# A change to a kernel

A Trainium2 kernel in raw Bass. Each change is traced through the code before it is run; then its result is given, and at the end why.

## The inputs

From the reference program:

~~~python
D_MODEL = 1024
BATCH = 1
SEQ = 256
DEPTH = 1
PLE_DIM = 256
HEAD_DIM = 64
NSA_HEADS = 8
NSA_KV_GROUPS = 2
NSA_GROUP_SIZE = NSA_HEADS // NSA_KV_GROUPS
NSA_CMP_LEN = 32
NSA_CMP_STRIDE = 16
NSA_SLC_BLOCK = 64
NSA_SLC_TOPK = 16
NSA_LOCAL_BLOCKS = 2
NSA_WINDOW = 512
DSA_HEADS = 8
IDX_HEADS = 8
IDX_DIM = 32
DSA_TOPK_MAX = 256
Q_BLOCK = 128
REL_BUCKETS = 32
REL_MAX_EXACT = 16
REL_MAX_DIST = 128
N_EXPERTS = 32
TOP_K = 4
D_FF = 1024
SWIGLU_LIMIT = 7.0
SWIGLU_ALPHA = 1.702
MOE_ROWS = 256
EPS = 1e-6
NEG_INF = -1e30
NSA_W = NSA_HEADS * HEAD_DIM
DSA_W = DSA_HEADS * HEAD_DIM
IN_SPLITS = (NSA_W, 6 * NSA_KV_GROUPS * HEAD_DIM, 3 * NSA_HEADS, DSA_W, DSA_W, DSA_W,
             IDX_HEADS * IDX_DIM, IDX_DIM, IDX_HEADS, D_MODEL, D_MODEL)
D_IN = sum(IN_SPLITS)
kernel_name = "hybrid_nsa_dsa_moe_block"
_drawn_inputs = setup_inputs
def setup_inputs(seed: int = 0) -> dict:
    key = jax.random.key(seed)
    ks = jax.random.split(key, 32)
    f32 = jnp.float32
    def nrm(k, shape, fan_in):
        return jax.random.normal(k, shape, f32) * (fan_in ** -0.5)
    def gain(k, shape):
        return 1.0 + 0.1 * jax.random.normal(k, shape, f32)
    L, dh = DEPTH, HEAD_DIM
    return {
        "x": jax.random.normal(ks[0], (BATCH, SEQ, D_MODEL), f32),
        "p": jax.random.normal(ks[1], (DEPTH, BATCH, SEQ, PLE_DIM), f32),
        "w_in": nrm(ks[2], (L, D_MODEL, D_IN), D_MODEL),
        "g_mix": gain(ks[3], (L, D_MODEL)),
        "g_q_nsa": gain(ks[4], (L, dh)),
        "g_k_nsa": gain(ks[5], (L, dh)),
        "g_q_dsa": gain(ks[6], (L, dh)),
        "g_k_dsa": gain(ks[7], (L, dh)),
        "pe_ck": 0.5 * jax.random.normal(ks[8], (L, NSA_CMP_LEN, dh), f32),
        "w_ck1": nrm(ks[9], (L, NSA_CMP_LEN, dh, dh), NSA_CMP_LEN * dh),
        "w_ck2": nrm(ks[10], (L, dh, dh), dh),
        "pe_cv": 0.5 * jax.random.normal(ks[11], (L, NSA_CMP_LEN, dh), f32),
        "w_cv1": nrm(ks[12], (L, NSA_CMP_LEN, dh, dh), NSA_CMP_LEN * dh),
        "w_cv2": nrm(ks[13], (L, dh, dh), dh),
        "w_branch_a": nrm(ks[14], (L, NSA_W, D_MODEL), NSA_W),
        "w_branch_b": nrm(ks[15], (L, DSA_W, D_MODEL), DSA_W),
        "w_out": nrm(ks[16], (L, D_MODEL, D_MODEL), D_MODEL),
        "rel_bias": 0.5 * jax.random.normal(ks[17], (REL_BUCKETS, NSA_HEADS + DSA_HEADS), f32),
        "g_ffn": gain(ks[18], (L, D_MODEL)),
        "w_router": nrm(ks[19], (L, D_MODEL, N_EXPERTS), D_MODEL),
        "b_router": 0.01 * jax.random.normal(ks[20], (L, N_EXPERTS), f32),
        "w_e1": nrm(ks[21], (L, N_EXPERTS, D_MODEL, 2 * D_FF), D_MODEL),
        "b_e1": 0.01 * jax.random.normal(ks[22], (L, N_EXPERTS, 2 * D_FF), f32),
        "w_e2": nrm(ks[23], (L, N_EXPERTS, D_FF, D_MODEL), D_FF),
        "b_e2": 0.01 * jax.random.normal(ks[24], (L, N_EXPERTS, D_MODEL), f32),
        "g_ple": gain(ks[25], (L, D_MODEL)),
        "w_ple": nrm(ks[26], (L, PLE_DIM, D_MODEL), PLE_DIM),
        "w_ple_gate": nrm(ks[27], (L, D_MODEL, D_MODEL), D_MODEL),
    }
def setup_inputs(seed=0):
    import zlib
    import numpy as np
    out = dict(_drawn_inputs(seed))
    spreads = {}
    factors = {'b_router': 2.967, 'b_e1': 8.0, 'b_e2': 8.0, 'g_ple': 3.34}
    for name, (base, spread) in spreads.items():
        noise = np.random.default_rng([zlib.crc32(name.encode()), seed]).standard_normal(out[name].shape)
        drawn = base * np.exp(spread * noise) if base else spread * noise
        out[name] = __import__('jax').numpy.asarray(drawn.astype(out[name].dtype))
    for name, factor in factors.items():
        out[name] = (out[name] * factor).astype(out[name].dtype)
    return out
~~~

## The kernel

This version passes the check below. Parts that the changes do not touch are left out, as marked.

~~~python
import math
from contextlib import ExitStack
import numpy as np
import concourse.bass as bass
from concourse import mybir
F32 = mybir.dt.float32
BF16 = mybir.dt.bfloat16
I32 = mybir.dt.int32
ALU = mybir.AluOpType
ACT = mybir.ActivationFunctionType
AX = mybir.AxisListType
P = 128
SEQ, DM = 256, 1024
TT = SEQ // P
KT = DM // P
DH, HEADS, GROUPS, HPG = 64, 8, 2, 4
CMP_LEN, CMP_STRIDE = 32, 16
NCMP = (SEQ - CMP_LEN) // CMP_STRIDE + 1
CMP_SEEN = [(P * (t + 1) - CMP_LEN) // CMP_STRIDE + 1 for t in range(TT)]
IH, ID = 8, 32
KEEP = 64
BUCKETS, MAX_EXACT, MAX_DIST = 32, 16, 128
NE, TOPK, DFF = 32, 4, 1024
LIMIT, ALPHA = 7.0, 1.702
EPS = 1e-6
NEG = -1e30
BLOCKED, TAKEN = -3e38, -3.4e38
PLE = 256
SLOTS = 64
ROUNDS = SEQ // SLOTS
PIECES = 6
PLE_AFTER = 12
NS = 9
PLE_AT = PLE_AFTER * PIECES
REST_SLOTS = [0, 1, 2, 3, 6, 7]
UP = 4
RUN = 2
RUN2 = 4
O_NQ, O_KV, O_NG, O_DQ, O_DK, O_DV, O_IQ, O_IK, O_IW, O_GA = 0, 512, 1280, 1304, 1816, 2328, 2840, 3096, 3128, 3136
ZW = O_GA
CHUNKS = [(O_IQ, O_GA - O_IQ), (O_DQ, 512), (O_DK, 512), (O_NQ, 512), (O_KV, 512), (O_KV + 512, O_DQ - O_KV - 512),
          (O_DV, 512), (O_GA, 512), (O_GA + 512, 512), (O_GA + 1024, 512), (O_GA + 1536, 512)]
NZ = len(CHUNKS)
C_IX, C_DQ, C_DK, C_NQ, C_N1, C_N2, C_DV, C_G = range(8)
ORDER = ["T:G", "T:X0", "T:X1", "T:X2", "T:X3", "Z0", "ER", "Z1", "T:IX0", "T:IX1", "Z2", "I", "T:DQ0", "T:DQ1", "Z3",
         "T:DK0", "T:DK1", "Z4", "T:NQ0", "T:NQ1", "Z5", "Z6", "T:K0", "T:K1", "T:R0", "T:R1", "T:PE"]
UNITS = [("dsa", t, j) for t in (0, 1) for j in range(4)] + [(b, t, j) for t in (0, 1) for j in range(4) for b in ("slc", "win")]
NU = len(UNITS)
STEPS = NU + 4
STAGE_AT = {1: "HID", 5: "CMPKV", 7: "T:KC", 8: "T:CS"}
HIDDEN_AT, KEYS_AT, NORMED_AT, C_SOFT = 3, 5, 6, 9
C_AFTER = 8
TJOBS = [x for x in ORDER if x.startswith("T:")]
for _u in range(STEPS):
    if STAGE_AT.get(_u, "").startswith("T:"):
        TJOBS.append(STAGE_AT[_u])
    if 3 <= _u < NU + 3:
        TJOBS += [f"U{_u - 3}"] + (["T:C0", "T:C1"] if _u - 3 == C_AFTER else [])
NT = len(TJOBS)
LATE = [(c, t, k) for c in range(C_G, NZ) for t in range(TT) for k in range(KT)]
LATE_OF = []
for _u in range(STEPS):
    _n = 3 if _u < 16 else 1 if _u < NU else 2
    LATE_OF.append(LATE[:_n])
    LATE = LATE[_n:]
assert not LATE
WBUF = [0, 1, 2, 0, 1, 2, 0, 1, 0, 2, 3]
NITEM = 16
GATED = [(0, 0, 512), (0, 512, 512), (1, 0, 512), (1, 512, 256), (1, 768, 256)]
def item_of(u):
    return u if u < 8 else 8 + (u - 8) // 2
def block_kernel(nc, io, out):
    ctx = ExitStack()
    with ctx:
        def sb(name, words):
            return ctx.enter_context(nc.sbuf_tensor(name, [P, words], F32))
        def sem(name):
            return ctx.enter_context(nc.semaphore(name))
# ... lines 79 to 85 left out
        ps = [ctx.enter_context(nc.psum_tensor(f"ps{b}", [P, 512], F32)) for b in range(8)]
        class Take:
            def __init__(self, t, at=0):
                self.t, self.at = t, at
            def __call__(self, *shape, parts=P, dt=F32):
                n = int(np.prod(shape))
                words = n if dt != BF16 else (n + 1) // 2
# ... lines 93 to 102 left out
        def bc(ap, n):
            return ap.unsqueeze(len(ap.shape)).to_broadcast(list(ap.shape) + [n])
        def bm(ap, n):
            s = list(ap.shape)
            return ap.unsqueeze(1).to_broadcast([s[0], n] + s[1:])
# ... lines 108 to 123 left out
        S = m(TT, SLOTS, dt=BF16)
# ... lines 125 to 137 left out
        PT = w(2, 4, P)
# ... lines 139 to 167 left out
        L = ring[:, 22528:24576].rearrange("p (b h s) -> p b h s", b=4, h=2)
        hTv = hT[:, :].rearrange("p (k t) -> p k t", k=KT)
        x = xres[:, :].rearrange("p (t d) -> p t d", t=TT)
        gates = gat[:, :].rearrange("p (t n) -> p t n", t=TT)
        oTv = oT[:, :].rearrange("p (m j t) -> p m j t", m=2, j=4)
        wa = wbuf[:, 0:4096].rearrange("p (j n) -> p j n", j=4)
        wb = wbuf[:, 4096:8192].rearrange("p (j n) -> p j n", j=4)
        wo = wbuf[:, 8192:16384].rearrange("p (k n) -> p k n", k=KT)
        merged, mtmp = xn, sq
# ... lines 177 to 196 left out
        ERW = 384
        er_dram = nc.dram_tensor("rel_rows", [16, ERW], F32).ap()
        er_rep = nc.dram_tensor("rel_rows_repeated", [16, P, ERW], F32).ap()
# ... lines 200 to 204 left out
        gates_ready, zeroed, x_sq, x_rs, t_ps, t_ev, z_ps, z_ev = (
            sem(n) for n in ("gates_ready", "zeroed", "x_sq", "x_rs", "t_ps", "t_ev", "z_ps", "z_ev"))
# ... lines 207 to 215 left out
        pr_ps, pr_used, mg_ready, wo_ps, x2_ready, f_sq, f_rs = (
            sem(n) for n in ("pr_ps", "pr_used", "mg_ready", "wo_ps", "x2_ready", "f_sq", "f_rs"))
# ... lines 218 to 220 left out
        dve_ch, pool_ch, act_ch = sem("dve_chain"), sem("pool_chain"), sem("act_chain")
        class Chain:
            def __init__(self, eng, s):
                self.eng, self.s, self.n = eng, s, 0
            def __call__(self, ins):
                self.n += 1
                ins.then_inc(self.s, 1)
                self.eng.wait_ge(self.s, self.n)
        NORMS = [("dq", O_DQ, 8, 2, DH ** -0.5), ("dk", O_DK, 8, 3, 1.0), ("nq", O_NQ, 8, 0, DH ** -0.5),
                 ("ks", O_KV + 256, 2, 1, 1.0), ("kw", O_KV + 512, 2, 1, 1.0)]
        NORM_CHUNK = [C_DQ, C_DK, C_NQ, C_N1, C_N2]
        def expert_sems(tag):
            names = ("pieces_used", "s_ready", "sel_ready", "xe_ps", "xe_ready", "gc_ready", "lin_ready", "glu_ready", "sig_ready",
                     "act_ready", "at_ps", "at_ready", "wst_ps", "ws_ready", "wst_ready", "out_ready")
            return {n: sem(f"{n}_{tag}") for n in names}
# ... lines 236 to 240 left out
        def position(n):
            return n if n < PLE_AT else n + 1
        def place(g, j, i, late):
            at = PIECES * j + i + late
            first_uses = 1 - (late and at % NS == PLE_AT % NS)
            return at % NS, g * 32 + 16 * (at // NS + first_uses)
        def load(eng, e, i, at, signal):
            if i < UP:
                eng.dma_start(slots[at].rearrange("p (r n) -> p r n", r=RUN), w1[e, i]).then_inc(signal, 16)
            else:
                eng.dma_start(slots[at].rearrange("p (r n) -> p r n", r=RUN2), w2[e, i - UP]).then_inc(signal, 16)
        def load_first(eng, n):
            eng_slot = position(n) % NS
            load(eng, n // PIECES, n % PIECES, eng_slot, piece[eng_slot])
        def rows_of(k):
            at = (k // RUN) * RUN * P + k % RUN
            return slice(at, at + RUN * P - RUN + 1, RUN)
# ... lines 258 to 261 left out
            def gather(start=False):
                for k in range(KT):
                    if start and k % 4 == 0:
                        te.wait_ge(hp_ready, 3 + k // 4)
                    for t in range(TT):
                        for q in range(3):
                            l = mm(O[:, k * SLOTS:(k + 1) * SLOTS], hp[:, q, t, rows_of(k)], S[:, t, :],
                                   start=t == 0 and q == 0, stop=t == TT - 1 and q == 2)
                l.then_inc(s["xe_ps"], 1)
            def scatter(start=False):
                for t in range(TT):
                    for n in range(2):
                        h = slice(n * SLOTS, (n + 1) * SLOTS)
                        l = mm(ps[4 + 2 * t + n][:, :], wST[h, t * P:(t + 1) * P], oe[h, :], start=start, stop=False, skip_group_check=True)
                return l
# ... lines 277 to 326 left out
                def three(g, late, start=False):
                    for j in range(3):
                        visit(g * 3 + j, lambda i: place(g, j, i, late), start=start and j == 0)
# ... lines 330 to 362 left out
        def ple_act(sc):
            sc.wait_ge(pt_ps, 1)
            nc.scalar.copy(pT, ps[3][:, :].rearrange("p (k t) -> p k t", k=2)).then_inc(pt_ev, 1)
            for i in range(4):
                sc.wait_ge(pl_ps, i + 1)
                nc.scalar.copy(pl[:, i // 2, (i % 2) * 512:(i % 2 + 1) * 512], ps[(0, 1, 3, 0)[i]][:, :]).then_inc(pl_ev, 1)
# ... lines 369 to 373 left out
            def visit(it):
                sc.wait_ge(s["gc_ready"], it + 1)
                nc.scalar.activation(sg, gc, ACT.Sigmoid, scale=ALPHA).then_inc(s["sig_ready"], 1)
                sc.wait_ge(s["wst_ps"], it + (1 + a["pre"]))
                nc.scalar.copy(wST, ps[3][:, 0:TT * P]).then_inc(s["wst_ready"], 1)
                sc.wait_ge(s["at_ps"], it + 1)
                nc.scalar.copy(actT.rearrange("p j t -> p (j t)"), ps[3][:, :]).then_inc(s["at_ready"], 1)
                sc.wait_ge(s["pieces_used"], it * PIECES + PIECES)
                nc.scalar.copy(oe, ps[2][:, :]).then_inc(s["out_ready"], 1)
# ... lines 383 to 391 left out
        def expert_dve(ve, a):
            s, col, d = a["s"], a["col"], nc.vector
            i1 = iota1[:, 0, :]
            def one_hot(c):
                for t in range(TT):
                    l = d.tensor_scalar(S[:, t, :], i1, rank[:, t, c], None, ALU.is_equal)
                l.then_inc(s["s_ready"], 1)
            def pick(e):
                d.tensor_copy(sel, idmod[0:96, e].to_broadcast([96, SLOTS])).then_inc(s["sel_ready"], 1)
            def take_rows():
                d.tensor_tensor(xeT, ps[2][:, :].rearrange("p (k c) -> p k c", k=KT), bc(gT[:, 16:24], SLOTS), ALU.mult).then_inc(s["xe_ready"], 1)
# ... lines 403 to 413 left out
            with ve.Fori(0, a["visits"]) as it:
# ... lines 415 to 423 left out
                ve.wait_ge(s["lin_ready"], it + 1)
                d.scalar_tensor_tensor(lin, lin, 1.0, gc, ALU.add, ALU.mult).then_inc(s["glu_ready"], 1)
                ve.wait_ge(s["glu_ready"], it + 1)
                ve.wait_ge(s["sig_ready"], it + 1)
# ... lines 428 to 433 left out
        def largest(eng):
            eng.wait_ge(ranks_taken, 1)
            return eng.value_load(cmaxi[0:1, 0:1], min_val=0, max_val=SEQ)
        with nc.Block() as block:
            @block.sync
            def _(sp):
                sp.dma_start(x[:, :, :], io["x"][0].rearrange("(t p) d -> p t d", p=P)).then_inc(ld_x, 16)
                w_in = io["w_in"][0].rearrange("(k p) n -> p k n", p=P)
                for c, (o, n) in enumerate(CHUNKS):
# ... lines 443 to 445 left out
                    if before:
                        sp.wait_ge(z_ps, 2 * (before[-1] + 1))
                    if WBUF[c] == 3:
                        sp.wait_ge(h_ps, 1)
# ... lines 450 to 463 left out
                    if c == 2:
                        for a, name in enumerate(("w_ck1", "w_cv1")):
                            sp.dma_start(wck1[:, a], io[name][0].rearrange("(l q) d e -> (q d) l e", q=2)).then_inc(ld_ck, 16)
                sp.wait_ge(z_ps, 2 * (NZ - 2))
                for g in range(2):
                    sp.dma_start(wa[g * DH:(g + 1) * DH], io["w_branch_a"][0].rearrange("(g j d) n -> g d j n", g=2, j=4)[g]).then_inc(ld_wab, 16)
                sp.dma_start(wb[:, :, :], io["w_branch_b"][0].rearrange("(j p) n -> p j n", p=P)).then_inc(ld_wab, 16)
                sp.wait_ge(z_ps, 2 * NZ)
                sp.dma_start(wo[:, :, :], io["w_out"][0].rearrange("(k p) n -> p k n", p=P)).then_inc(ld_wo, 16)
                sp.wait_ge(o_ev, NITEM)
                for n in range(5):
# ... lines 475 to 515 left out
            def _(pool):
# ... lines 517 to 528 left out
                def rsqrt(dst, src, scale, done):
                    ch(g.tensor_scalar(dst, src, scale, EPS, ALU.mult, ALU.add))
                    n = src.shape
                    e = half[0:n[0], 0:int(np.prod(n[1:]))]
                    if len(n) == 3:
                        e = e.rearrange("p (a b) -> p a b", a=n[1])
                    g.tensor_tensor(dst, dst, e, ALU.pow).then_inc(done, 1)
# ... lines 536 to 560 left out
                pool.wait_ge(selm_ready, 2)
                pool.wait_ge(t_ps, TJOBS.index("T:R1") + 1)
                for u in range(8):
                    _, t, j = UNITS[u]
# ... lines 565 to 568 left out
                    g.tensor_tensor(Bd[u % 2][:, :, 0:n], bias[:, 8 + 2 * j:10 + 2 * j, o:o + n], bm(selm[:, t, 0:n], 2),
                                    ALU.add).then_inc(bd_ready, 1)
                    if u == 7:
                        pool.wait_ge(n_var, 6)
# ... lines 573 to 582 left out
                pool.wait_ge(p_sq, 1)
                g.tensor_scalar(rs, ssx, 1.0 / DM, EPS, ALU.mult, ALU.add).then_inc(p_rs, 1)
                pool.wait_ge(p_rs, 1)
                g.tensor_tensor(rs, rs, half[:, 0:2], ALU.pow).then_inc(p_rs, 1)
            @block.scalar
            def _(sc):
# ... lines 589 to 593 left out
                sc.dma_start(gffn, io["g_ffn"][0].rearrange("(q c) -> q c", c=RUN * P)).then_inc(ld_const, 16)
                def tjob(name):
                    n = TJOBS.index(name)
                    b = ps[4 + n % 2]
                    sc.wait_ge(t_ps, n + 1)
                    t = int(name[-1]) if name[-1].isdigit() else 0
                    tc = slice(t * P, (t + 1) * P)
                    kind = name[2:].rstrip("0123456789")
                    if kind == "G":
                        a.copy(gT, b[:, 0:24]).then_inc(t_ev, 1)
                        sc.wait_ge(t_ev, n + 1)
                    elif kind == "X":
                        for i in range(2):
                            k = 2 * t + i
                            l = a.activation(hTv[:, k, :], b[:, i * SEQ:(i + 1) * SEQ], ACT.Copy, scale=gT[:, k:k + 1])
                        l.then_inc(t_ev, 1)
                    elif kind == "IX":
                        sc.wait_ge(zeroed, 2)
                        a.copy(iqT[:, :, tc], b[:, 0:2 * P].rearrange("p (a t) -> p a t", a=2))
                        for i in range(4):
                            l = a.copy(ikZ[32 * i:32 * i + 32, i, tc], b[32 * i:32 * i + 32, 2 * P:3 * P])
                        l.then_inc(t_ev, 1)
                    elif kind in ("DQ", "NQ"):
                        q = qdT if kind == "DQ" else qaT
                        a.copy(q[:, :, tc], b[:, :].rearrange("p (j t) -> p j t", j=4)).then_inc(t_ev, 1)
                    elif kind == "DK":
                        v4 = b[:, :].rearrange("p (j t) -> p j t", j=4)
                        a.copy(kZd[0:DH, :, 0, tc], v4[0:DH])
                        a.copy(kZd[DH:P, :, 1, tc], v4[DH:P]).then_inc(t_ev, 1)
                    elif kind == "K":
                        for i, kz in enumerate((kZs, kZw)):
                            for g in range(2):
                                l = a.copy(kz[g * DH:(g + 1) * DH, g, tc], b[g * DH:(g + 1) * DH, i * P:(i + 1) * P])
                        l.then_inc(t_ev, 1)
                    elif kind == "R":
                        a.copy(rawT[:, :, :, tc], b[:, :].rearrange("p (a g t) -> p a g t", a=2, g=2)).then_inc(t_ev, 1)
                    elif kind == "PE":
                        a.copy(peT, b[:, 0:32].rearrange("p (a l) -> p a l", a=2)).then_inc(t_ev, 1)
                    elif kind == "KC":
                        for g in range(2):
                            l = a.copy(kcZ[g * DH:(g + 1) * DH, g, 0:NCMP], b[g * DH:(g + 1) * DH, 0:NCMP])
                        l.then_inc(t_ev, 1)
                    elif kind == "CS":
                        a.copy(csb, b[:, 0:2 * P].rearrange("p (t n) -> p t n", t=TT)).then_inc(t_ev, 1)
                    elif kind == "C":
                        a.copy(PcT[:, t], b[:, 0:2 * P].rearrange("p (a t) -> p a t", a=2)).then_inc(t_ev, 1)
                def stage_act(stage):
                    if stage.startswith("T:"):
                        tjob(stage)
                    elif stage == "HID":
                        sc.wait_ge(h_ps, 1)
                        a.activation(hsg, ps[7][0:DH, 0:60].rearrange("p (a n) -> p a n", a=2), ACT.Exp, scale=-1.0).then_inc(h_exp, 1)
                    elif stage == "CMPKV":
                        sc.wait_ge(kc_copied, 1)
                        sc.wait_ge(zeroed, 1)
                        for g in range(2):
                            for j in range(4):
                                l = a.copy(V4[32 * j:32 * j + 32, g, j, :], ps[6][32 * j:32 * j + 32, (2 + g) * DH:(3 + g) * DH])
                        l.then_inc(v4_ready, 1)
                for stage in ORDER:
                    if stage.startswith("T:"):
                        tjob(stage)
                    elif stage == "ER":
                        sc.wait_ge(er_ps, 1)
                        a.copy(erow, ps[6][0:16, 0:384]).then_inc(er_sb, 1)
                    elif stage[0] == "Z":
                        c = int(stage[1:])
                        o, n = CHUNKS[c]
                        for t in range(TT):
                            sc.wait_ge(z_ps, 2 * c + t + 1)
                            src = ps[2 * (c % 2) + t][:, 0:n]
                            if c == 0 and t == 0:
                                sc.wait_ge(x_rs, 1)
                            a.activation(z[:, t, o:o + n], src, ACT.Copy, scale=rs[:, t:t + 1]).then_inc(z_ev, 1)
                        if c == C_N2:
                            sc.wait_ge(z_ev, 2 * c + 2)
                            a.activation(gsig, z[:, :, O_NG:O_NG + 24], ACT.Sigmoid)
                    elif stage == "I":
                        for i in range(6):
                            sc.wait_ge(i_ps, i + 1)
                            if i >= 2:
                                sc.wait_ge(i_used, i - 1)
                            a.activation(rl[:, i % 2, :], ps[7 - i % 2][:, :], ACT.Relu).then_inc(i_rl, 1)
                def exps(u):
                    n = P * (UNITS[u][1] + 1)
                    sc.wait_ge(s_log, u + 1)
                    for h in range(2):
                        l = a.activation(L[:, u % 4, h, 0:n], L[:, u % 4, h, 0:n], ACT.Exp, bias=nmx[:, u % 4, h:h + 1], accum_out=ssum[:, u % 4, h:h + 1])
                    l.then_inc(s_exp, 1)
                def evac_p(u):
                    nb = UNITS[u][1] + 1
                    n = TJOBS.index(f"U{u}")
                    sc.wait_ge(t_ps, n + 1)
                    if u >= 2:
                        sc.wait_ge(o_ps, u - 1)
                    a.copy(PT[:, u % 2, 0:2 * nb, :], ps[4 + n % 2][:, 0:2 * nb * P].rearrange("p (a t) -> p a t", t=P)).then_inc(t_ev, 1)
                def evac_o(u):
                    if u >= 8 and (u - 8) % 2 == 0:
                        return
                    i = item_of(u)
                    kind, t, j = UNITS[u]
                    sc.wait_ge(o_ps, u + 1)
                    a.copy(oTv[:, 1 if i < 8 else 0, j, t * P:(t + 1) * P], ps[6 + i % 2][:, 0:P]).then_inc(o_ev, 1)
                def late_copies(u):
                    for c, t, k in LATE_OF[u]:
                        if k == KT - 1:
                            o = CHUNKS[c][0] - O_GA
                            sc.wait_ge(st_er, 16)
                            sc.wait_ge(z_ps, 2 * c + t + 1)
                            a.activation(gates[:, t, o:o + 512], ps[t][:, :], ACT.Copy, scale=rs[:, t:t + 1]).then_inc(z_ev, 1)
                for u in range(STEPS):
                    if u < NU:
# ... lines 706 to 722 left out
                late_copies(STEPS - 1)
                sc.wait_ge(z_ev, 2 * NZ)
                for t in range(TT):
                    a.activation(gates[:, t, :], gates[:, t, :], ACT.Sigmoid).then_inc(gates_ready, 1)
                def merged_copy(n):
                    k = NT + n
                    sc.wait_ge(t_ps, k + 1)
                    t, k0 = n // 2, 4 * (n % 2)
                    a.copy(hTv[:, k0:k0 + 4, t * P:(t + 1) * P], ps[4 + k % 2][:, :].rearrange("p (k t) -> p k t", k=4)).then_inc(t_ev, 1)
                def x_copy(n):
                    k = NT + 4 + n
                    sc.wait_ge(t_ps, k + 1)
                    if n == 0:
                        sc.wait_ge(wo_ps, 2)
                    t, k0 = n // 2, 4 * (n % 2)
                    a.copy(xT[t][:, k0:k0 + 4, :], ps[4 + k % 2][:, :].rearrange("p (k t) -> p k t", k=4)).then_inc(t_ev, 1)
                def hi(t):
                    sc.wait_ge(f_rs, t + 1)
                    for n in range(2):
                        c = slice(n * 512, (n + 1) * 512)
                        a.activation(hp[:, 0, t, c], x[:, t, c], ACT.Copy, scale=rs[:, t:t + 1]).then_inc(h0_ready, 1)
                def mid(t):
                    for n in range(2):
                        sc.wait_ge(xr_ready, 2 * t + n + 1)
                        c = slice(n * 512, (n + 1) * 512)
                        a.copy(hp[:, 1, t, c], xr[t][:, c]).then_inc(h0_ready, 1)
# ... lines 749 to 783 left out
            def _(ve):
# ... lines 785 to 793 left out
                def norm_sq(n):
                    _, o, h, _, _ = NORMS[n]
                    ve.wait_ge(z_ev, 2 * (NORM_CHUNK[n] + 1))
                    src = z[:, :, o:o + h * DH]
                    ch(d.tensor_tensor(sq[:, :, 0:h * DH], src, src, ALU.mult))
                    d.tensor_reduce(r16[:, :, 0:h], sq[:, :, 0:h * DH].rearrange("p t (h e) -> p t h e", h=h), AX.X, ALU.add).then_inc(n_var, 1)
                def norm_mul(n, at):
                    name, o, h, g, s = NORMS[n]
# ... lines 802 to 818 left out
                def ch_sig(l):
                    qn_n[0] += 1
                    l.then_inc(qn_ready, 1)
                    ve.wait_ge(qn_ready, qn_n[0])
                qn_n = [0]
                ve.wait_ge(z_ev, 2)
                for t in range(TT):
                    d.tensor_copy(qn[:, t, 0:P].rearrange("p (r e) -> p r e", r=4), bm(z[:, t, O_IK:O_IK + ID], 4))
# ... lines 827 to 848 left out
                def topk(t):
                    ve.wait_ge(score_cut, t + 1)
                    n = P * (t + 1)
                    for r in range(KEEP // 8):
                        ch(d.max(m8, score[:, t, 0:n]))
                        ch(d.match_replace(score[:, t, 0:n], m8, score[:, t, 0:n], TAKEN))
                    d.tensor_scalar(selm[:, t, 0:n], score[:, t, 0:n], (BLOCKED + TAKEN) / 2, NEG, ALU.is_gt, ALU.mult).then_inc(selm_ready, 1)
                topk(0)
                norm_sq(2)
                ve.wait_ge(t_ps, TJOBS.index("T:DK1") + 1)
                norm_mul(2, 0)
                topk(1)
                norm_sq(3)
                ve.wait_ge(t_ps, TJOBS.index("T:NQ1") + 1)
                norm_mul(3, 0)
                norm_sq(4)
# ... lines 865 to 868 left out
                l.then_inc(dup_ready, 1)
                ve.wait_ge(t_ev, TJOBS.index("T:PE") + 1)
                for kv in range(2):
                    for q in range(2):
# ... lines 873 to 878 left out
                def mark(ins):
                    ch.n += 1
                    ins.then_inc(dve_ch, 1)
                    return ch.n
# ... lines 883 to 898 left out
                def compressed_end():
                    lv = [cL[:, t, :, 0:CMP_SEEN[t]] for t in range(TT)]
                    ve.wait_ge(c_exp, 2)
                    for t in range(TT):
                        l = mark(d.tensor_reduce(cst[:, t, 2, :], lv[t], AX.X, ALU.add))
                    ve.wait_ge(dve_ch, l)
                    ch(d.tensor_scalar(cst[:, :, 2, :], cst[:, :, 2, :], 1e-30, None, ALU.max))
                    ch(d.reciprocal(cst[:, :, 3, :], cst[:, :, 2, :]))
                    ch(d.tensor_tensor(cst[:, :, 3, :], cst[:, :, 3, :], gsig[:, :, 0:24:3], ALU.mult))
                    for t in range(TT):
                        d.tensor_tensor(P32[:, t, :, 0:CMP_SEEN[t]], lv[t], bc(cst[:, t, 3, :], CMP_SEEN[t]), ALU.mult).then_inc(c_ready, 1)
                ve.wait_ge(ld_bias, 16)
                for u in range(NU + 2):
# ... lines 912 to 957 left out
                    if u == KEYS_AT:
# ... lines 959 to 961 left out
                        kc = kcs[0:NCMP]
                        ch(d.tensor_tensor(kcq[0:NCMP], kc, kc, ALU.mult))
                        d.tensor_reduce(ckr[0:NCMP, 2:4], kcq[0:NCMP], AX.X, ALU.add).then_inc(n_var, 1)
                    if u == NORMED_AT:
                        ve.wait_ge(n_rs, 6)
                        ch(d.tensor_tensor(kcq[0:NCMP], kc, bc(ckr[0:NCMP, 0:2], DH), ALU.mult))
                        d.tensor_tensor(kcs[0:NCMP], kcq[0:NCMP], bm(gqk[0:NCMP, 1, :], 2), ALU.mult).then_inc(kcn_ready, 1)
                    if u == C_SOFT:
                        compressed()
                    if u == C_SOFT + 1:
                        compressed_end()
                for i in range(4):
                    t, n = i // 2, (i % 2) * 512
                    ve.wait_ge(pr_ps, i + 1)
                    ve.wait_ge(gates_ready, t + 1)
                    ch(d.tensor_tensor(mtmp[:, 0, :], ps[2 * (i % 2)][:, :], gates[:, t, n:n + 512], ALU.mult))
                    ch(d.tensor_tensor(mtmp[:, 1, :], ps[2 * (i % 2) + 1][:, :], gates[:, t, DM + n:DM + n + 512], ALU.mult))
                    d.tensor_tensor(merged[:, t, n:n + 512], mtmp[:, 0, :], mtmp[:, 1, :], ALU.add).then_inc(pr_used, 1)
                    ve.wait_ge(pr_used, i + 1)
                ve.wait_ge(ld_b1, 48)
                d.tensor_copy(b1p, b1f).then_inc(b1_sub, 1)
                ve.wait_ge(b1_sub, 1)
                def b1_rest(i, rows):
                    if i:
                        ve.wait_ge(b1_cast, i)
                    d.tensor_tensor(b1f[rows], b1f[rows], b1p[rows], ALU.subtract).then_inc(b1_sub, 1)
                b1_rest(0, slice(0, 2 * NE))
                ve.wait_ge(ld_route, 32)
                d.tensor_tensor(wr, wr, bc(gT[:, 16:24], NE), ALU.mult).then_inc(wr_ready, 1)
                def add(i):
                    t, c = i // 2, slice((i % 2) * 512, (i % 2 + 1) * 512)
                    ve.wait_ge(wo_ps, i + 1)
                    d.tensor_tensor(x[:, t, c], ps[i][:, :], x[:, t, c], ALU.add).then_inc(x2_ready, 1)
                def square(i):
                    t, c = i // 2, slice((i % 2) * 512, (i % 2 + 1) * 512)
                    ve.wait_ge(x2_ready, i + 1)
                    l = d.tensor_tensor_reduce(out=xr[t][:, c], in0=x[:, t, c], in1=x[:, t, c], scale=1.0 / DM,
                                               scalar=EPS if i % 2 == 0 else sm2[:, t, 0:1],
                                               op0=ALU.mult, op1=ALU.add, accum_out=sm2[:, t, 0:1] if i % 2 == 0 else ssx[:, t:t + 1])
                    if i % 2 == 0:
                        ch(l)
                    else:
                        l.then_inc(f_sq, 1)
                def remainder(t, n):
                    c = slice(n * 512, (n + 1) * 512)
                    ve.wait_ge(h0_ready, 4 * t + n + 1)
                    d.scalar_tensor_tensor(xr[t][:, c], x[:, t, c], rs[:, t:t + 1], hp[:, 0, t, c], ALU.mult, ALU.subtract).then_inc(xr_ready, 1)
                def last_part(t, n):
                    c = slice(n * 512, (n + 1) * 512)
                    ve.wait_ge(h0_ready, 4 * t + 2 + n + 1)
                    d.tensor_tensor(hp[:, 2, t, c], xr[t][:, c], hp[:, 1, t, c], ALU.subtract).then_inc(hp_ready, 1)
                def choose(t):
                    ve.wait_ge(rt_ps, t + 1)
                    ch(d.scalar_tensor_tensor(lg[:, t, :], ps[6 + t][:, 0:NE], rs[:, t:t + 1], br, ALU.mult, ALU.add))
                    ch(d.max(top8[:, t, :], lg[:, t, :]))
                    ch(d.memset(top8[:, t, TOPK:8], -TAKEN))
                    ch(d.match_replace(lgx[:, t, :], top8[:, t, :], lg[:, t, :], TAKEN))
                    d.tensor_scalar(Mb[:, t, :], lgx[:, t, :], (BLOCKED + TAKEN) / 2, None, ALU.is_lt).then_inc(m_ready, 1)
# ... lines 1020 to 1068 left out
                def add_y(i):
                    t, n = i // 2, (i % 2) * 512
                    d.tensor_tensor(x[:, t, n:n + 512], x[:, t, n:n + 512], ps[4 + i][:, :], ALU.add).then_inc(x3_ready, 1)
                def gained(t):
                    ve.wait_ge(p_ps, 2 * t + 2)
                    d.tensor_tensor(x3T[:, 4:KT, t * P:(t + 1) * P], ps[2 * t + 1][:, :].rearrange("p (k t) -> p k t", k=4),
                                    bc(gT[:, 12:16], P), ALU.mult).then_inc(p_dve, 1)
# ... lines 1076 to 1086 left out
                for i, (t, n, w_) in enumerate(GATED):
                    ve.wait_ge(g_sig, i + 1)
                    d.tensor_tensor(sgate[:, i % 2, 0:w_], sgate[:, i % 2, 0:w_], pl[:, t, n:n + w_], ALU.mult).then_inc(g_used, 1)
                    ve.wait_ge(g_used, i + 1)
                    d.tensor_tensor(x[:, t, n:n + w_], x[:, t, n:n + w_], sgate[:, i % 2, 0:w_], ALU.add).then_inc(o_ready, 1)
            @block.tensor
            def _(te):
                mm, tr = nc.tensor.matmul, nc.tensor.transpose
                te.wait_ge(ld_const, 16 * 4)
                def tbank(n):
                    if n >= 2:
                        te.wait_ge(t_ev, n - 1)
                    return ps[4 + n % 2]
                def tjob(name):
                    n = TJOBS.index(name)
                    b = tbank(n)
                    t = int(name[-1]) if name[-1].isdigit() else 0
                    kind = name[2:].rstrip("0123456789")
                    if kind == "G":
                        tr(b[:, 0:16], grow, ident[0:16, 0:16])
                        for r in range(RUN):
                            l = tr(b[:, 16 + r:24:RUN], gffn[:, r:RUN * P:RUN], ident[0:KT // RUN, 0:KT // RUN])
                    elif kind == "X":
                        te.wait_ge(ld_x, 16)
                        for i in range(2):
                            for q in range(TT):
                                l = tr(b[:, i * SEQ + q * P:i * SEQ + (q + 1) * P], x[:, q, (2 * t + i) * P:(2 * t + i + 1) * P], ident)
                    elif kind == "IX":
                        te.wait_ge(ikrep_ready, 1)
                        for i in range(2):
                            tr(b[:, i * P:(i + 1) * P], z[:, t, O_IQ + i * P:O_IQ + (i + 1) * P], ident)
                        l = tr(b[:, 2 * P:3 * P], qn[:, t, 0:P], ident)
                    elif kind in ("DQ", "DK", "NQ"):
                        te.wait_ge(qn_ready, {"DQ": 1, "DK": 2, "NQ": 3}[kind])
                        for j in range(4):
                            l = tr(b[:, j * P:(j + 1) * P], qn[:, t, j * P:(j + 1) * P], ident)
                    elif kind == "K":
                        te.wait_ge(qn_ready, 5)
                        tr(b[:, 0:P], qn[:, t, 0:P], ident)
                        l = tr(b[:, P:2 * P], qn[:, t, P:2 * P], ident)
                    elif kind == "R":
                        te.wait_ge(dup_ready, 1)
                        for i in range(4):
                            l = tr(b[:, i * P:(i + 1) * P], sq[:, t, i * P:(i + 1) * P], ident)
                    elif kind == "PE":
                        te.wait_ge(ld_small, 16 * 8)
                        for i in range(2):
                            l = tr(b[:, i * 16:(i + 1) * 16], pe_in[:, i, :], ident[0:16, 0:16])
                    elif kind == "KC":
                        te.wait_ge(kcn_ready, 1)
                        l = tr(b[:, 0:NCMP], kcs[0:NCMP].rearrange("c g d -> c (g d)"), ident[0:NCMP, 0:NCMP])
                    elif kind == "CS":
                        te.wait_ge(t_ev, TJOBS.index("T:KC") + 1)
                        te.wait_ge(v4_ready, 1)
                        for q in range(TT):
                            for j in range(4):
                                l = mm(b[:, q * P + j * 32:q * P + (j + 1) * 32], qaT[:, j, q * P:(q + 1) * P],
                                       kcZ.rearrange("p g c -> p (g c)"), start=True, stop=True)
                    elif kind == "C":
                        te.wait_ge(c_ready, t + 1)
                        for g in range(2):
                            l = tr(b[:, g * P:(g + 1) * P], P32[:, t, 4 * g:4 * g + 4, :].rearrange("p j c -> p (j c)"), ident)
                    l.then_inc(t_ps, 1)
                for stage in ORDER:
                    if stage.startswith("T:"):
                        tjob(stage)
                    elif stage[0] == "Z":
                        c = int(stage[1:])
                        o, n = CHUNKS[c]
                        te.wait_ge(ld_w[WBUF[c]], 16 * WBUF[0:c + 1].count(WBUF[c]))
                        te.wait_ge(t_ev, 5)
                        if c >= 2:
                            te.wait_ge(z_ev, 2 * (c - 1))
                        wv = wbuf[:, WBUF[c] * 4096:WBUF[c] * 4096 + KT * n].rearrange("p (k n) -> p k n", k=KT)
                        for t in range(TT):
                            for k in range(KT):
                                l = mm(ps[2 * (c % 2) + t][:, 0:n], hTv[:, k, t * P:(t + 1) * P], wv[:, k, :], start=k == 0, stop=k == KT - 1)
                            l.then_inc(z_ps, 1)
                    elif stage == "ER":
                        te.wait_ge(ld_tab, 48)
                        mm(ps[6][0:16, 0:384], tab, onehot, start=True, stop=True).then_inc(er_ps, 1)
                    elif stage == "I":
                        te.wait_ge(t_ev, TJOBS.index("T:IX1") + 1)
                        for i in range(6):
                            if i == 1:
                                te.wait_ge(er_sb, 1)
                            if i >= 2:
                                te.wait_ge(i_rl, i - 1)
                            if i < 4:
                                lhs, rhs = iqT[:, i // 2, P:2 * P], ikZ[:, 2 * (i % 2):2 * (i % 2) + 2, :]
                            else:
                                lhs, rhs = iqT[:, i - 4, 0:P], ikZ[:, :, 0:P]
                            mm(ps[7 - i % 2][:, :], lhs, rhs, start=True, stop=True).then_inc(i_ps, 1)
                def stage_pe(stage):
                    if stage.startswith("T:"):
                        tjob(stage)
                    elif stage == "HID":
                        te.wait_ge(ld_ck, 32)
                        te.wait_ge(zb_ready, 1)
# ... lines 1186 to 1198 left out
                def scores(u):
                    kind, t, j = UNITS[u]
                    n = P * (t + 1)
                    if u < 2:
                        te.wait_ge(z_ev, 2 * (C_G - 1))
                    else:
                        te.wait_ge(s_log, u - 1)
                    q, k = {"dsa": (qdT, kZd[:, j]), "slc": (qaT, kZs), "win": (qaT, kZw)}[kind]
                    mm(ps[2 + u % 2][:, 0:2 * n], q[:, j, t * P:(t + 1) * P], k[:, :, 0:n], start=True, stop=True).then_inc(s_ps, 1)
                def flip(u):
                    t = UNITS[u][1]
                    b = tbank(TJOBS.index(f"U{u}"))
                    te.wait_ge(s_prob, u + 1)
                    for h in range(2):
                        for s in range(t + 1):
                            l = tr(b[:, (h * (t + 1) + s) * P:(h * (t + 1) + s + 1) * P], L[:, u % 4, h, s * P:(s + 1) * P], ident)
                    l.then_inc(t_ps, 1)
                def values(u):
                    kind, t, j = UNITS[u]
                    i = item_of(u)
                    te.wait_ge(t_ev, TJOBS.index(f"U{u}") + 1)
                    if i >= 2:
                        te.wait_ge(o_ev, i - 1)
                    if u == 2:
                        te.wait_ge(kc_copied, 1)
                        te.wait_ge(v4_ready, 1)
                    dst = [ps[6 + i % 2][h * DH:(h + 1) * DH, 0:P] for h in range(2)]
                    if kind == "slc":
                        for h in range(2):
                            mm(dst[h], V4[:, h, j, :], PcT[:, t, h, :], start=True, stop=False)
                    for s_ in range(t + 1):
                        for h in range(2):
                            o = {"dsa": O_DV + (2 * j + h) * DH, "slc": O_KV + 3 * P + h * DH, "win": O_KV + 5 * P + h * DH}[kind]
                            l = mm(dst[h], z[:, s_, o:o + DH], PT[:, u % 2, h * (t + 1) + s_, :], start=kind == "dsa" and s_ == 0,
                                   stop=kind != "slc" and s_ == t)
                    l.then_inc(o_ps, 1)
                def late(c, t, k):
                    if t == 0 and k == 0:
                        te.wait_ge(ld_w[WBUF[c]], 16 * WBUF[0:c + 1].count(WBUF[c]))
                    if k == 0:
                        te.wait_ge(z_ev, 2 * c + t - 1)
                    l = mm(ps[t][:, :], hTv[:, k, t * P:(t + 1) * P],
                           wbuf[:, WBUF[c] * 4096 + k * 512:WBUF[c] * 4096 + (k + 1) * 512], start=k == 0, stop=k == KT - 1)
                    if k == KT - 1:
                        l.then_inc(z_ps, 1)
                for u in range(STEPS):
                    if u < NU:
                        scores(u)
                    if u in STAGE_AT:
                        stage_pe(STAGE_AT[u])
                    if 3 <= u < NU + 3:
                        flip(u - 3)
                        if u - 3 == C_AFTER:
                            tjob("T:C0")
                            tjob("T:C1")
                    for step in LATE_OF[u]:
                        late(*step)
                    if u >= 4:
                        values(u - 4)
                te.wait_ge(ld_wab, 48)
                te.wait_ge(o_ev, NITEM)
                te.wait_ge(z_ev, 2 * NZ)
                def branch(i):
                    t, n = i // 2, (i % 2) * 512
                    if i >= 2:
                        te.wait_ge(pr_used, i - 1)
                    for m_ in range(2):
                        for j in range(4):
                            l = mm(ps[2 * (i % 2) + m_][:, :], oTv[:, m_, j, t * P:(t + 1) * P], (wa, wb)[m_][:, j, n:n + 512], start=j == 0, stop=j == 3)
                    l.then_inc(pr_ps, 1)
                def half_rows(src, n, at, cols):
                    b = tbank(NT + at)
                    t, k0 = n // 2, 4 * (n % 2)
                    for i in range(4):
                        l = tr(b[:, i * P:(i + 1) * P], src[:, t, cols(k0 + i)], ident)
                    l.then_inc(t_ps, 1)
                def merged_rows(n):
                    te.wait_ge(pr_used, n + 1)
                    half_rows(merged, n, n, lambda k: slice(k * P, (k + 1) * P))
                def w_out(i, ks=range(KT)):
                    t, n = i // 2, (i % 2) * 512
                    if ks[0] == 0:
                        te.wait_ge(t_ev, NT + 2 * t + 2)
                        te.wait_ge(pr_used, 3 + t)
                    for k in ks:
                        l = mm(ps[i][:, :], hTv[:, k, t * P:(t + 1) * P], wo[:, k, n:n + 512], start=k == 0, stop=k == KT - 1)
                    if ks[-1] == KT - 1:
                        l.then_inc(wo_ps, 1)
                def x_rows(n):
                    te.wait_ge(x2_ready, n + 1)
                    half_rows(x, n, 4 + n, rows_of)
                def router(t, ks):
                    te.wait_ge(t_ev, NT + 4 + 2 * t + (ks[-1] // 4 + 1))
                    for k in ks:
                        l = mm(ps[6 + t][:, 0:NE], xT[t][:, k, :], wr[:, k, :], start=k == 0, stop=k == KT - 1)
                    if ks[-1] == KT - 1:
                        l.then_inc(rt_ps, 1)
                branch(0)
                branch(1)
                branch(2)
                merged_rows(0)
# ... lines 1300 to 1322 left out
                mm(rk[:, 0:2 * NE], tri_ones[:, 0, :], Mb.rearrange("p t e -> p (t e)"), start=True, stop=False, skip_group_check=True)
                mm(rk[:, NE:2 * NE], tri_ones[:, 1, :], Mb[:, 0, :], start=False, stop=True, skip_group_check=True).then_inc(rk_ps, 1)
                for t in range(TT):
                    l = mm(ps[6][:, P:P + NE], tri_ones[:, 1, :], Mb[:, t, :], start=t == 0, stop=t == TT - 1)
                l.then_inc(rk_ps, 1)
                n_max = expert_pe(te, first)
                with te.If(n_max > SLOTS):
                    expert_pe(te, rest)
                def x3_rows(t, m_):
                    te.wait_ge(x3_ready, 2 * t + m_ + 1)
                    for k in range(4):
                        l = tr(ps[2 * t + m_][:, k * P:(k + 1) * P], x[:, t, (4 * m_ + k) * P:(4 * m_ + k + 1) * P], ident)
                    l.then_inc(p_ps, 1)
                def gate(i):
                    t, n, w_ = GATED[i]
                    if i == 4:
                        te.wait_ge(g_sig, 1)
                    for k in range(KT):
                        if k % 4 == 0:
                            te.wait_ge((p_act, p_dve)[k // 4], t + 1)
                        l = mm(ps[4 + i % 4][:, 0:w_], x3T[:, k, t * P:(t + 1) * P], wple_g[k // 4][:, k % 4, n:n + w_], start=k == 0, stop=k == KT - 1)
                    l.then_inc(g_ps, 1)
# ... lines 1345 to 1371 left out
INS = ["x", "p", "w_in", "g_mix", "g_q_nsa", "g_k_nsa", "g_q_dsa", "g_k_dsa", "pe_ck", "w_ck1", "w_ck2", "pe_cv", "w_cv1", "w_cv2",
       "w_branch_a", "w_branch_b", "w_out", "rel_bias", "g_ffn", "w_router", "b_router", "w_e1", "b_e1", "w_e2", "b_e2", "g_ple",
       "w_ple", "w_ple_gate"]
def kernel(**inputs):
    import concourse.bacc as bacc
    from concourse.bass_utils import run_bass_kernel_spmd
    nc = bacc.Bacc("TRN2", target_bir_lowering=False, num_devices=1)
    arrays = {n: np.ascontiguousarray(inputs[n]) for n in INS}
    arrays.update(constants())
    io = {n: nc.dram_tensor(f"in_{n}", a.shape, mybir.dt.from_np(a.dtype), kind="ExternalInput").ap() for n, a in arrays.items()}
    out = nc.dram_tensor("out_0", (1, SEQ, DM), F32, kind="ExternalOutput").ap()
    block_kernel(nc, io, out)
    r = run_bass_kernel_spmd(nc, [{f"in_{n}": a for n, a in arrays.items()}], core_ids=[0])
    return r.results[0]["out_0"]
~~~

## The check

Each version is built for the chip and then run in the instruction-level simulator with its race detector on. The run must end, and the outputs must be finite and agree with the reference within bounds. A version can fail by a data race, a semaphore race, a deadlock, NaN or inf, wrong values, a read of memory that it has not written, or a refusal by the build. The simulator fills memory that was never written with NaN and refuses most reads of bytes that still belong to an earlier tile. The race detector takes semaphore waits and drains, with what follows from them, as order. Queue order serves between TensorE's matmuls and transposes, except in the row-tile case below; on another engine it does not order a compute instruction's write after an earlier compute instruction's read, whatever the distance. It also counts as data races, when nothing orders them, two engines on one PSUM bank and 32-partition quadrant, reads included; two matmuls from different row tiles of one tiling mode into one bank and quadrant; and two Pool instructions in which different Q7 cores both read or both write the same 16 partitions, the cores being counted from each operand's start partition. A wait on an engine's compute instruction covers its earlier compute instructions. Most reads of SBUF or PSUM bytes last written under another tensor's name are refused, padding included.

## Change 1, to the kernel above

~~~diff
--- before.py
+++ after.py
@@ -43,13 +43,19 @@
 NZ = len(CHUNKS)
 C_IX, C_DQ, C_DK, C_NQ, C_N1, C_N2, C_DV, C_G = range(8)
 ORDER = ["T:G", "T:X0", "T:X1", "T:X2", "T:X3", "Z0", "ER", "Z1", "T:IX0", "T:IX1", "Z2", "I", "T:DQ0", "T:DQ1", "Z3",
-         "T:DK0", "T:DK1", "Z4", "T:NQ0", "T:NQ1", "Z5", "Z6", "T:K0", "T:K1", "T:R0", "T:R1", "T:PE"]
+         "T:DK0", "T:DK1", "Z4", "T:NQ0", "T:NQ1", "Z5", "Z6 0 0:8", "T:K0", "T:K1", "Z6 1 0:4", "T:R0", "T:R1", "T:PE", "Z6 1 4:8"]
 UNITS = [("dsa", t, j) for t in (0, 1) for j in range(4)] + [(b, t, j) for t in (0, 1) for j in range(4) for b in ("slc", "win")]
 NU = len(UNITS)
 STEPS = NU + 4
 STAGE_AT = {1: "HID", 5: "CMPKV", 7: "T:KC", 8: "T:CS"}
 HIDDEN_AT, KEYS_AT, NORMED_AT, C_SOFT = 3, 5, 6, 9
 C_AFTER = 8
+def product(stage):
+    c, *part = stage[1:].split()
+    if not part:
+        return int(c), [(t, range(KT)) for t in range(TT)]
+    lo, hi = (int(k) for k in part[1].split(":"))
+    return int(c), [(int(part[0]), range(lo, hi))]
 TJOBS = [x for x in ORDER if x.startswith("T:")]
 for _u in range(STEPS):
     if STAGE_AT.get(_u, "").startswith("T:"):
@@ -657,9 +663,9 @@
                         sc.wait_ge(er_ps, 1)
                         a.copy(erow, ps[6][0:16, 0:384]).then_inc(er_sb, 1)
                     elif stage[0] == "Z":
-                        c = int(stage[1:])
+                        c, parts = product(stage)
                         o, n = CHUNKS[c]
-                        for t in range(TT):
+                        for t in [t for t, ks in parts if ks[-1] == KT - 1]:
                             sc.wait_ge(z_ps, 2 * c + t + 1)
                             src = ps[2 * (c % 2) + t][:, 0:n]
                             if c == 0 and t == 0:
@@ -974,8 +980,8 @@
                     t, n = i // 2, (i % 2) * 512
                     ve.wait_ge(pr_ps, i + 1)
                     ve.wait_ge(gates_ready, t + 1)
-                    ch(d.tensor_tensor(mtmp[:, 0, :], ps[2 * (i % 2)][:, :], gates[:, t, n:n + 512], ALU.mult))
-                    ch(d.tensor_tensor(mtmp[:, 1, :], ps[2 * (i % 2) + 1][:, :], gates[:, t, DM + n:DM + n + 512], ALU.mult))
+                    ch(d.tensor_tensor(mtmp[:, 0, :], ps[2 - 2 * (i % 2)][:, :], gates[:, t, n:n + 512], ALU.mult))
+                    ch(d.tensor_tensor(mtmp[:, 1, :], ps[3 - 2 * (i % 2)][:, :], gates[:, t, DM + n:DM + n + 512], ALU.mult))
                     d.tensor_tensor(merged[:, t, n:n + 512], mtmp[:, 0, :], mtmp[:, 1, :], ALU.add).then_inc(pr_used, 1)
                     ve.wait_ge(pr_used, i + 1)
                 ve.wait_ge(ld_b1, 48)
@@ -991,7 +997,7 @@
                 def add(i):
                     t, c = i // 2, slice((i % 2) * 512, (i % 2 + 1) * 512)
                     ve.wait_ge(wo_ps, i + 1)
-                    d.tensor_tensor(x[:, t, c], ps[i][:, :], x[:, t, c], ALU.add).then_inc(x2_ready, 1)
+                    d.tensor_tensor(x[:, t, c], ps[(i + 2) % 4][:, :], x[:, t, c], ALU.add).then_inc(x2_ready, 1)
                 def square(i):
                     t, c = i // 2, slice((i % 2) * 512, (i % 2 + 1) * 512)
                     ve.wait_ge(x2_ready, i + 1)
@@ -1151,17 +1157,18 @@
                     if stage.startswith("T:"):
                         tjob(stage)
                     elif stage[0] == "Z":
-                        c = int(stage[1:])
+                        c, parts = product(stage)
                         o, n = CHUNKS[c]
                         te.wait_ge(ld_w[WBUF[c]], 16 * WBUF[0:c + 1].count(WBUF[c]))
                         te.wait_ge(t_ev, 5)
                         if c >= 2:
                             te.wait_ge(z_ev, 2 * (c - 1))
                         wv = wbuf[:, WBUF[c] * 4096:WBUF[c] * 4096 + KT * n].rearrange("p (k n) -> p k n", k=KT)
-                        for t in range(TT):
-                            for k in range(KT):
+                        for t, ks in parts:
+                            for k in ks:
                                 l = mm(ps[2 * (c % 2) + t][:, 0:n], hTv[:, k, t * P:(t + 1) * P], wv[:, k, :], start=k == 0, stop=k == KT - 1)
-                            l.then_inc(z_ps, 1)
+                            if ks[-1] == KT - 1:
+                                l.then_inc(z_ps, 1)
                     elif stage == "ER":
                         te.wait_ge(ld_tab, 48)
                         mm(ps[6][0:16, 0:384], tab, onehot, start=True, stop=True).then_inc(er_ps, 1)
@@ -1250,21 +1257,23 @@
                         flip(u - 3)
                         if u - 3 == C_AFTER:
                             tjob("T:C0")
-                            tjob("T:C1")
                     for step in LATE_OF[u]:
                         late(*step)
+                    if u - 3 == C_AFTER:
+                        tjob("T:C1")
                     if u >= 4:
                         values(u - 4)
                 te.wait_ge(ld_wab, 48)
                 te.wait_ge(o_ev, NITEM)
-                te.wait_ge(z_ev, 2 * NZ)
                 def branch(i):
                     t, n = i // 2, (i % 2) * 512
+                    if i == 1:
+                        te.wait_ge(z_ev, 2 * NZ)
                     if i >= 2:
                         te.wait_ge(pr_used, i - 1)
                     for m_ in range(2):
                         for j in range(4):
-                            l = mm(ps[2 * (i % 2) + m_][:, :], oTv[:, m_, j, t * P:(t + 1) * P], (wa, wb)[m_][:, j, n:n + 512], start=j == 0, stop=j == 3)
+                            l = mm(ps[2 - 2 * (i % 2) + m_][:, :], oTv[:, m_, j, t * P:(t + 1) * P], (wa, wb)[m_][:, j, n:n + 512], start=j == 0, stop=j == 3)
                     l.then_inc(pr_ps, 1)
                 def half_rows(src, n, at, cols):
                     b = tbank(NT + at)
@@ -1281,7 +1290,7 @@
                         te.wait_ge(t_ev, NT + 2 * t + 2)
                         te.wait_ge(pr_used, 3 + t)
                     for k in ks:
-                        l = mm(ps[i][:, :], hTv[:, k, t * P:(t + 1) * P], wo[:, k, n:n + 512], start=k == 0, stop=k == KT - 1)
+                        l = mm(ps[(i + 2) % 4][:, :], hTv[:, k, t * P:(t + 1) * P], wo[:, k, n:n + 512], start=k == 0, stop=k == KT - 1)
                     if ks[-1] == KT - 1:
                         l.then_inc(wo_ps, 1)
                 def x_rows(n):
~~~

### Trace

**Step 1. The hunks.**
- `ORDER`: `"Z6"` becomes `"Z6 0 0:8"`, `"Z6 1 0:4"` and `"Z6 1 4:8"`, spread between the K, R and PE transposes. `product` parses them. Touched: banks 0 and 1, `z_ps`, `z_ev`.
- Scalar Z stage: only parts whose `ks[-1]` is 7 are evacuated.
- Vector merge: reads banks `2 - 2*(i%2)` and `3 - 2*(i%2)`.
- `add(i)`: reads `ps[(i + 2) % 4]`.
- TensorE Z stage: loops over `parts`; `z_ps` rises only when k ends at 7.
- TensorE step loop: `T:C1` moves behind `LATE_OF[u]`. The `z_ev >= 2*NZ` wait moves from before branch 0 to branch 1. `branch` writes banks `2 - 2*(i%2) + m_`.
- `w_out`: writes `ps[(i + 2) % 4]`.

**Step 2. Parsing.** `"Z6 0 0:8"[1:].split()` gives `'6','0','0:8'`, hence `(6, [(0, range(0,8))])`. The others give `(6, [(1, range(0,4))])` and `(6, [(1, range(4,8))])`. `"Z0"` has no parts and gives both t over all eight k. `TJOBS` keeps only `"T:"` names, whose order is unchanged, so all its indices stand.

**Step 3. Does the split sum stay whole?** Chunk 6 uses banks `2*(6%2)+t`, which are 0 and 1. For t=1, k=0 has `start`, k=1..3 accumulate, then transposes K0, K1 do not touch bank 1, since `tbank` returns banks 4 and 5. R0, R1 and PE also go to 4 and 5. Then k=4..7 accumulate and k=7 has `stop`. The Trainium skill's PSUM page says a first matmul clears has-written bits only in its own bank, so bank 1 keeps its partial sum. Operands are `hTv` and `wbuf` buffer 0. The printed reload of buffer 0 (chunk 8) waits `z_ps >= 2*(6+1)=14`, raised after k=7. The weights survive until then.

**Step 4. Counts of chunk 6.** `z_ps` is 12 after Z5, 13 after the first stage, unchanged by the 0:4 stage, and 14 after 4:8. Scalar waits 13 for bank 0, skips 0:4, and waits 14 for bank 1. Each `l` incremented is the last matmul of its t. TensorE's start wait is `z_ev >= 2*(6-1)=10`, which covers Z4's evacuation of banks 0 and 1. No count is off.

**Step 5. Can the later evacuation of z leave a reader early?** `z_ev` 14 now arrives after T:PE's copy.
- `scores(0)` asks for 12, covering banks 2 and 3 of Z5.
- `late(7,0,0)` asks for 13, bank 0's evacuation.
- `late(7,1,0)` asks for 14, bank 1's.
- `norm_sq(4)` asks for 12.
- `values(0)` reads `z[:, 0, O_DV...]` and waits `t_ev >= index("U0")+1`. Scalar's evacuation of U0 follows both Z6 evacuations on its queue, and a wait on a compute instruction covers its engine's earlier compute instructions. Units with t=1 come later still.

Vector's `t_ev >= T:PE + 1` no longer covers bank 1's evacuation, but no printed Vector or Pool access uses bank 1 or the `O_DV` columns before the merge.

**Step 6. Cycle around the split?** TensorE needs `qn_ready` 5 for K, `dup_ready` for R, and `ld_small` for PE, now before `z_ps` reaches 14. The printed producers ask `z_ev` for at most 12 before these. The lines around `dup_ready` and part of the sync loop are left out. The raw compressed keys and values lie in `O_KV` columns of chunk 4, so that data does not need chunk 6. Chunk 8's load waits for 14. Whether a small load stands behind it is in an unseen line; nothing printed shows it.

**Step 7. `T:C1` behind the late steps.** `u - 3 == C_AFTER` means u=11. Each u below 16 takes three steps, so u=11 holds entries 33, 34, 35: `(9,0,1)`, `(9,0,2)`, `(9,0,3)`. None has k=0, so none waits for `z_ev` or `ld_w`; none has k=7, so Scalar's `late_copies(11)` has nothing to await. Scalar may therefore wait for C1 in either order without a cycle. C1's bank is opposite to C0's and its `tbank` wait covers U8's evacuation. Late writes bank 0 only. The `t_ps` numbering stays U8, C0, C1, U9, as in `TJOBS`.

**Step 8. Is `PcT` ready?** `values(8)` runs at u=12, after `flip(9)`, whose `tbank` at index U8+3 waits `t_ev >= U8+2`; that is C0's copy. The t=1 slc units come several flips later and cover C1 likewise.

**Step 9. Branch 0 before the `z_ev` wait.** It writes banks 2 and 3. Their last users are `scores(22)` and `scores(23)`. Was `ps[3]` fully read? `flip(23)` waits `s_prob >= 24`; the probabilities come from the logits taken out of that bank, and `exps(23)` itself waits `s_log >= 24`. The `o_ev >= 16` wait also stands after it. Late products used banks 0 and 1, which branch 0 avoids. Branch 1 writes 0 and 1 after `z_ev >= 22`, raised by the final late copy. Scalar raises `o_ev` and `z_ev` without needing `pr_ps`, so there is no cycle.

**Step 10. Merge pairs.** i=0: TensorE 2,3; Vector 2,3. i=1: 0,1 on both. i=2: 2,3 after `pr_used >= 1`. i=3: 0,1 after `pr_used >= 2`. The m_=0 bank goes with `gates[:, t, n...]` and m_=1 with the `DM +` half. Vector's waits `pr_ps` and `gates_ready` remain.

**Step 11. `w_out` and `add`.** i=0 and 1 write banks 2 and 3, waiting `pr_used >= 3`, which is merge 2, the last reader of both. i=2 and 3 write banks 0 and 1, waiting `pr_used >= 4`, merge 3. `add(i)` reads the same `(i+2)%4` after `wo_ps >= i+1`. Had only the branch banks moved, w_out 0 would have met branch 3; the rotation removes that.

**Step 12. Next users of banks 0 to 3.** Banks 0 and 1 are now last read by adds 2 and 3. `x_rows(3)` waits `x2_ready >= 4`, so TensorE work after it follows every add. The router uses banks 6 and 7. Lines holding the exact order before `rk`, and `expert_pe`, are left out; nothing printed puts a bank 0 or 1 write earlier.

**Step 13. Forecast.** No fault was found. The riskiest new access is branch 0's write of banks 2 and 3 ahead of the `z_ev` wait, closed by `te.wait_ge(s_prob, u + 1)` at u=23 and `te.wait_ge(o_ev, NITEM)`. Residual doubt sits in the unseen sync, dup and expert lines. The version is expected to pass.

Verdict before the run: it passes the check (chance of passing: 88 in 100).

### Result

The version passed the check. It also gave the right result on a Trainium2 chip.

## Why change 1 passed

A near version failed with a data race:

~~~text
PsumBankConflict: PSUM bank conflict (core 0): DVE READ(ps0) and the earlier PE WRITE(ps0) both use PSUM bank 0, partitions 0-31, and nothing orders them: the earlier instruction is PE instruction #531 and engine DVE is only synchronized with PE instructions through #519.
Prior Instruction I-2853 :  PE Matmult out=[dt.float32@ps0_set:[[512, 128], [1, 512]]] in=[dt.float32@wbuf_set+15360:[[16384, 128], [1, 512]], dt.float32@hT_set+1792:[[2048, 128], [1, 128]]] start_tensor_calc=False stop_tensor_calc=True tile_size=(128, 128) tile_position=(0, 0)  update:S[wo_ps]++1
[cut]
~~~

From that version to this one:

~~~diff
--- before.py
+++ after.py
@@ -998,5 +998,5 @@
                     t, c = i // 2, slice((i % 2) * 512, (i % 2 + 1) * 512)
                     ve.wait_ge(wo_ps, i + 1)
-                    d.tensor_tensor(x[:, t, c], ps[i][:, :], x[:, t, c], ALU.add).then_inc(x2_ready, 1)
+                    d.tensor_tensor(x[:, t, c], ps[(i + 2) % 4][:, :], x[:, t, c], ALU.add).then_inc(x2_ready, 1)
                 def square(i):
                     t, c = i // 2, slice((i % 2) * 512, (i % 2 + 1) * 512)
@@ -1291,5 +1291,5 @@
                         te.wait_ge(pr_used, 3 + t)
                     for k in ks:
-                        l = mm(ps[i][:, :], hTv[:, k, t * P:(t + 1) * P], wo[:, k, n:n + 512], start=k == 0, stop=k == KT - 1)
+                        l = mm(ps[(i + 2) % 4][:, :], hTv[:, k, t * P:(t + 1) * P], wo[:, k, n:n + 512], start=k == 0, stop=k == KT - 1)
                     if ks[-1] == KT - 1:
                         l.then_inc(wo_ps, 1)
~~~

The easiest place to break was the handover of PSUM banks from the merges to `w_out`. After the change, merges 0 and 2 read banks 2 and 3, and merges 1 and 3 read banks 0 and 1. `te.wait_ge(pr_used, 3 + t)` asks only for 3 at t=0, which covers merge 2 but not merge 3. `ps[(i + 2) % 4]` therefore sends `w_out` 0 and 1 to banks 2 and 3, whose last reader is merge 2. `w_out` 2 and 3 take banks 0 and 1 after `pr_used` 4. `add` reads with the same index.

The near version kept `ps[i]` in both places. The message's write has `update:S[wo_ps]++1`, `hT_set+1792` (k=7, t=0) and `wbuf_set+15360` (8192 + 7·1024, n=0). That is the last matmul of `w_out(0)`, into bank 0. The message does not name the Vector instruction. It is likely merge 3's first product, since `add(0)` waits for `wo_ps` 1. Vector was ordered only through PE instruction #519, likely the end of branch 3.

The message applies the deciding rule: two engines on one bank and quadrant with nothing ordering them. The Trainium skill's PSUM page says the same and calls it a hardware error. The near version was not run on a chip.

The trace in hindsight. Step 11 decided it: it matched `pr_used` 3 and 4 to the last reader of each bank pair and foresaw the near version's conflict. Step 3 is false in "then transposes K0, K1 do not touch bank 1". `ORDER` puts K0 and K1 before `"Z6 1 0:4"`, and only R0, R1 and PE stand between the halves; the sum stays whole all the same. Steps 6 and 12 rested on left-out sync, dup and expert lines, and step 7 on the left-out part of Scalar's loop. The pass shows no deadlock or conflict there.

To carry over. When a change permutes PSUM banks between phases, list each bank's last reader under the new map and check that the next writer's semaphore count reaches that reader, since an old count such as `3 + t` may cover only the other pair.
